# A change to a kernel

A Trainium2 kernel in raw Bass. Each change is traced through the code before it is run; then its result is given, and at the end why.

## The inputs

From the reference program:

~~~python
D_MODEL = 1024
BATCH = 1
SEQ = 512
DEPTH = 1
DEC_BATCH = 8
DEC_SEQ = 1
PAST_LEN = 1024
PAGE_SIZE = 128
MIX_WIDTH = D_MODEL
CONV_CH = MIX_WIDTH // 2
CONV_K = 31
HEAD_DIM = 64
N_HEADS = (MIX_WIDTH - CONV_CH) // HEAD_DIM
N_KV = 2
GQA_R = N_HEADS // N_KV
ROT_DIM = HEAD_DIM // 4
ROPE_THETA = 500000.0
CMP_LEN = 32
CMP_STRIDE = 16
CMP_HIDDEN = 2 * HEAD_DIM
SEL_BLOCK = 64
N_SEL = 16
WINDOW = 512
Q_BLOCK = 64
D_FF = 4 * D_MODEL
N_IN = 2 * CONV_CH + N_HEADS * HEAD_DIM + 6 * N_KV * HEAD_DIM + 3 * N_HEADS
EPS = 1e-6
NEG = -1e30
kernel_name = 'hymba_conformer_nsa_decode_step'
~~~

The reference program's inputs, by name, type and shape:

~~~text
x_prompt: float32 [1, 512, 1024]
x_sample: float32 [8, 1, 1024]
cache_k_cmp: float32 [1, 80, 128, 2, 64]
cache_v_cmp: float32 [1, 80, 128, 2, 64]
cache_k_sel: float32 [1, 80, 128, 2, 64]
cache_v_sel: float32 [1, 80, 128, 2, 64]
cache_k_win: float32 [1, 8, 512, 2, 64]
cache_v_win: float32 [1, 8, 512, 2, 64]
cache_conv: float32 [1, 8, 30, 512]
page_table: int32 [8, 8]
g_pre_mix: float32 [1, 1024]
w_in: float32 [1, 1024, 2328]
conv_w: float32 [1, 31, 512]
conv_b: float32 [1, 512]
conv_ln_g: float32 [1, 512]
conv_ln_b: float32 [1, 512]
cmp_k_w1: float32 [1, 32, 64, 128]
cmp_k_b1: float32 [1, 128]
cmp_k_w2: float32 [1, 128, 64]
cmp_k_pe: float32 [1, 32, 64]
cmp_v_w1: float32 [1, 32, 64, 128]
cmp_v_b1: float32 [1, 128]
cmp_v_w2: float32 [1, 128, 64]
cmp_v_pe: float32 [1, 32, 64]
w_out: float32 [1, 1024, 1024]
g_post_mix: float32 [1, 1024]
g_pre_ffn: float32 [1, 1024]
w_up: float32 [1, 1024, 4096]
w_down: float32 [1, 4096, 1024]
g_post_ffn: float32 [1, 1024]
~~~

## The kernel

This version passes the check below. Parts that the changes do not touch are left out, as marked.

~~~python
from contextlib import ExitStack
import numpy as np
import concourse.bass as bass
from concourse import mybir
F32 = mybir.dt.float32
F32R = mybir.dt.float32r
BF16 = mybir.dt.bfloat16
I32 = mybir.dt.int32
U32 = mybir.dt.uint32
ALU = mybir.AluOpType
ACT = mybir.ActivationFunctionType
AX = mybir.AxisListType
P = 128
D = 1024
KT = D // P
TP = 512
NS = 8
T = TP + NS
HT = T // 2
QT = TP // P
CH = 512
CT = CH // P
TAPS = 31
HD = 64
NH = 8
G = 2
R = NH // G
PAST = 1024
PAGE = 128
NPG = PAST // PAGE
WIN = 512
STRIDE = 16
NCH_S = PAST // STRIDE
NCH_P = TP // STRIDE
NBLK = PAST // 64
EPS = 1e-6
NEG = -1e30
B_KV, B_Q, B_CK, B_CV, B_OUT, B_FFN = 4, 7, 9, 10, 11, 15
N_BLOCKS = B_FFN + 32
N_Z = 18
BW = KT * 2 * P
V_GPRE, V_CB, V_LG, V_LB, V_GPOST, V_GPRE2, V_GPOST2 = 0, 8, 12, 16, 20, 28, 36
V_B1, V_CW, V_PE = 44, 46, 46 + CT * TAPS
N_VEC = V_PE + 32
C_ID, C_PERM, C_COS, C_SIN = 0, 128, 256, 256 + T
C_MASK = C_SIN + T
C_VIS = C_MASK + 128
C_VISB = C_VIS + 128
C_HM = C_VISB + 128
C_BM = C_HM + 24
C_RS = C_BM + 8
C_EB = C_RS + 64
C_OV = C_EB + 64
C_J = C_OV + 16
C_CI = C_J + 14
C_PAR = C_CI + 2
N_C = C_PAR + 2
ROPE = (1, 0, 1, 0, 1, 0, 1, 1, 1, 1)
TOKSLOT = {0: 0, 1: 1, 2: 2, 4: 3}
UNITS = [(r, g, br, i) for r in range(R) for g in range(G) for br in range(2) for i in range(QT)]
N_UNITS = len(UNITS)
def FILL(u):
    return u // 4 * 17 + u % 4 * 4
def W2E(u):
    return u + 1 + (2 if u >= 3 else 0) + (4 if u >= 7 else 0)
DV_CMAX, DV_WMAX, DV_PN, DV_SMAX, DV_P = 1, 8, 12, 23, 33
DP_PN, DP_IM1, DP_IM2, DP_PT, DP_OT = 1, 2, 3, 4, 5
TV_SUM, TV_XC = 3, 4
TV_NRM = TV_XC + CT + 1
def hymba_step(nc, A):
    ctx = ExitStack()
    with ctx:
        def psum(name):
            return ctx.enter_context(nc.psum_tensor(name, [P, 2, 512], F32))
        def sem(name):
            return ctx.enter_context(nc.semaphore(name))
        def region(*groups):
            out, most = {}, 0
            for group in groups:
                size = 0
                with ExitStack() as scope:
                    for name, shape, dt in group:
                        out[name] = scope.enter_context(nc.sbuf_tensor(name, shape, dt))
                        n = int(np.prod(shape[1:])) * (2 if dt == BF16 else 4)
                        size += -(-n // 32) * 32
                most = max(most, size)
            ctx.enter_context(nc.sbuf_tensor("space_of_" + groups[0][0][0], [P, most // 4], F32))
            return out
        def sb(name, shape, dt=F32):
            return ctx.enter_context(nc.sbuf_tensor(name, shape, dt))
        xT = sb("xT", [P, KT, T])
        wraw = [sb(f"wraw{i}", [P, BW]) for i in range(2)]
        wH = [sb(f"wH{i}", [P, BW], F32R) for i in range(2)]
        wL = [sb(f"wL{i}", [P, BW], F32R) for i in range(2)]
        vec = sb("vec", [P, N_VEC])
        ones = sb("ones", [P, 2, P])
        epsc = sb("epsc", [P, 1])
        zero = sb("zero", [P, 1])
        ident = sb("ident", [P, P])
        sq = [sb(f"sq{i}", [P, T]) for i in range(2)]
        rb = sb("rb", [P, T])
# ... lines 102 to 107 left out
        actH, actL = a["actH"], a["actL"]
# ... lines 109 to 112 left out
        base_pre = [
            ("cst", [P, N_C - C_PERM], F32), ("identb", [P, P], BF16), ("maskb", [P, P], BF16),
            ("uP", [P, CT, TAPS - 1 + TP], F32), ("uS", [P, CT, NS, TAPS], F32), ("yC", [P, CT, T], F32),
            ("qT", [P, R, T], F32), ("kz", [P, 2, G, TP], F32), ("knew", [P, 2, NS], F32),
            ("vtok", [P, 2, QT + 1, P], F32), ("gtok", [P, QT + 1, 24], F32), ("w2", [P, 2, HD], F32),
            ("biasc", [P, 2], F32), ("kcBD", [P, HD], F32), ("vcBD", [P, 2, P], F32),
            ("pt_i", [P, 12], I32), ("idx", [P, 12], U32),
        ]
        ffn = [("hH", [P, 16, T], F32R), ("hL", [P, 16, T], F32R), ("fs", [P, KT, T], F32),
               ("rl0", [P, T], F32), ("rl1", [P, T], F32), ("h20", [P, T], F32), ("h21", [P, T], F32)]
        inproj = [("sg", [P, T], F32), ("zr0", [P, T], F32), ("zr1", [P, T], F32), ("zr2", [P, T], F32),
                  ("t1", [P, T], F32), ("t2", [P, T], F32), ("kf0", [P, T], F32), ("kf1", [P, T], F32),
                  ("ktok", [P, 4, QT + 1, P], F32), ("gT", [24, T], F32),
                  ("wg", [P, KT * 24], F32), ("wgH", [P, KT * 24], F32R), ("wgL", [P, KT * 24], F32R)]
        XW = 324
        cmp_ = [("XH0", [P, KT, XW], F32R), ("XH1", [P, KT, XW], F32R),
                ("XL0", [P, KT, XW], F32R), ("XL1", [P, KT, XW], F32R),
                ("hc0", [P, 320], F32), ("hc1", [P, 320], F32)]
        attn = [("KTb0", [P, 1536], F32), ("KTb1", [P, 1536], F32), ("PT", [P, 832], F32), ("PTn", [8, 128], F32),
# ... lines 132 to 143 left out
        with ExitStack() as pre:
            for name, shape, dt in base_pre:
                out[name] = pre.enter_context(nc.sbuf_tensor(name, shape, dt))
            for group in (inproj, cmp_, attn, tail):
                with ExitStack() as scope:
                    for name, shape, dt in group:
                        out[name] = scope.enter_context(nc.sbuf_tensor(name, shape, dt))
# ... lines 151 to 154 left out
        (sg, zr0, zr1, zr2, t1, t2, kf0, kf1, ktok, gT, wg, wgH, wgL) = (out[n] for n, _, _ in inproj)
        zr, kf = [zr0, zr1, zr2], [kf0, kf1]
        XH, XL = [out["XH0"], out["XH1"]], [out["XL0"], out["XL1"]]
        hc = [out["hc0"], out["hc1"]]
        (KTb0, KTb1, PT, PTn, Ss, Sw, Pd, Sc0, pnT, im1, im2, sb0, tj, tg, gB, nw, dsm, Qc, Qpad, od,
         Pb0, Pb1, Pb2, PTb0, PTb1, Pc0, Pc1, PcT, smc, smx, sms, smr) = (out[n] for n, _, _ in attn)
        KTb, Pb, PTb, Pc = [KTb0, KTb1], [Pb0, Pb1, Pb2], [PTb0, PTb1], [Pc0, Pc1]
        ysm, ac0, ac1, mixT = (out[n] for n, _, _ in tail)
        ac = [ac0, ac1]
        hH, hL, fs, rl0, rl1, h20, h21 = (out[n] for n, _, _ in ffn)
        rl, h2 = [rl0, rl1], [h20, h21]
        def C(c0, n, p0=0, p1=P):
            return cst[p0:p1, c0 - C_PERM:c0 - C_PERM + n]
        PA, PB, PR, PS = psum("PA"), psum("PB"), psum("PR"), psum("PS")
        PZ = [PA, PB]
        s_vec, s_cst, s_x, s_misc, s_wg, s_pt, s_us = (sem(n) for n in (
            "vec_loaded", "const_loaded", "x_loaded", "w2_loaded", "wg_loaded", "pt_loaded", "us_loaded"))
        s_raw = [sem(f"block_loaded{i}") for i in range(2)]
        s_whi, s_split, s_wgs = sem("block_hi"), sem("block_split"), sem("wg_split")
        s_init, s_initd, s_idx = sem("pool_init"), sem("dve_init"), sem("idx_ready")
        s_grp = sem("group_done")
        s_gmm = sem("gates_done")
        s_sq, s_st, s_std, s_rinv = sem("squared"), sem("mean_fed"), sem("std_ready"), sem("rinv_ready")
        s_nt, s_nh, s_nl = sem("norm_tmp"), sem("norm_hi"), sem("norm_lo")
# ... lines 179 to 182 left out
        s_out = sem("stores_done")
# ... lines 184 to 194 left out
        s_cS, s_cX, s_cP, s_cT, s_cE = (sem(n) for n in ("pc_scores", "pc_exp", "pc_probs", "pc_turned", "pc_evac"))
        s_cV = sem("pc_dve")
        s_pei, s_pel, s_pec = sem("xh_zeroed"), sem("xl_zeroed"), sem("pe_col_lo")
        s_tokst = sem("tokens_stored")
        s_S, s_mx, s_ex, s_pn, s_T, s_ev, s_pv, s_oh, s_ol = (sem(n) for n in (
            "att_scores", "att_max", "att_exp", "att_norm", "att_turned", "att_evac", "att_pv", "att_ohi", "att_olo"))
        s_sm = sem("att_small")
        s_tv, s_ta, s_tp = sem("tail_dve"), sem("tail_act"), sem("tail_pe")
        s_evt = sem("tile_evacuated")
        s_res = sem("residual_step")
        s_h2, s_hh, s_hl = sem("h_squared"), sem("h_hi"), sem("h_lo")
        s_fz = sem("fs_zeroed")
        s_y = sem("y_ready")
        block = ctx.enter_context(nc.Block())
        NORMS = range(4)
        A_wblk = A["wblk"]
        @block.sync
        def _(sp):
            sp.dma_start(vec[:, :], A["vecs"]).then_inc(s_vec, 16)
            sp.dma_start(ident[:, :], A["consts"][:, 0:P]).then_inc(s_vec, 16)
            sp.dma_start(xT[:, :, :], A["x_fm"]).then_inc(s_x, 16)
            for b in range(2):
                sp.dma_start(wraw[b][:, :], A_wblk[b]).then_inc(s_raw[b], 16)
            sp.dma_start(cst[:, :], A["consts"][:, P:N_C]).then_inc(s_cst, 16)
            sp.dma_start(uS[:, :, :, :], A["us0"]).then_inc(s_us, 16)
            sp.dma_start(wg[:, :], A["wgate"]).then_inc(s_wg, 16)
            sp.dma_start(w2[:, :, :], A["w2"]).then_inc(s_misc, 16)
            with sp.Fori(0, (N_BLOCKS - 3) // 2) as i:
                for s in range(2):
                    sp.wait_ge(s_split, 2 * i + 1 + s)
                    sp.dma_start(wraw[s][:, :], A_wblk[bass.ds(2 * i + 2 + s, 1)].rearrange("o p n -> (o p) n"))\
                        .then_inc(s_raw[s], 16)
            sp.wait_ge(s_split, N_BLOCKS - 2)
            sp.dma_start(wraw[0][:, :], A_wblk[N_BLOCKS - 1]).then_inc(s_raw[0], 16)
            for k in range(KT):
                sp.wait_ge(s_y, k + 1)
                sp.dma_start(A["y_fm"][:, k, :], xT[:, k, :]).then_inc(s_out, 16)
            sp.wait_ge(s_out, 16 * (KT + 4))
            sp.wait_ge(s_tokst, 16 * 10)
            sp.wait_ge(s_kcd, 16 * 2)
        @block.gpsimd
        def _(pool):
# ... lines 237 to 244 left out
            pool.wait_ge(s_init, 8)
            def split(b, s, raw_count, free_sem=None, free_count=0):
                pool.wait_ge(s_raw[s], raw_count)
                if free_sem is not None:
                    pool.wait_ge(free_sem, free_count)
                pool.tensor_tensor(wH[s][:, :], wraw[s][:, :], zero[:, :].broadcast_to([P, BW]), ALU.add)\
                    .then_inc(s_whi, 1)
                pool.wait_ge(s_whi, b + 1)
                pool.tensor_tensor(wL[s][:, :], wraw[s][:, :], wH[s][:, :].bitcast(F32), ALU.subtract)\
                    .then_inc(s_split, 1)
            split(0, 0, 16)
            split(1, 1, 16)
            pool.wait_ge(s_pt, 16)
            pool.wait_ge(s_cst, 16)
            pool.tensor_scalar(idx[:, 0:4], pt_i[:, 0:4], 8.0, C(C_CI, 1), ALU.mult, ALU.add).then_inc(s_idx, 1)
            pool.tensor_scalar(idx[:, 4:12], pt_i[:, 4:12], 16.0, C(C_CI + 1, 1), ALU.mult, ALU.add)\
                .then_inc(s_idx, 1)
# ... lines 262 to 266 left out
            pool.wait_ge(s_wgs, 1)
            pool.tensor_tensor(wgL[:, :], wg[:, :], wgH[:, :].bitcast(F32), ALU.subtract).then_inc(s_wgs, 1)
            split(8, 0, 16 * 5, s_grp, 14)
            split(9, 1, 16 * 5, s_grp, 16)
# ... lines 271 to 292 left out
            def dec_load(i):
                kv, b = divmod(i, NS)
                pool.indirect_dma_start(rks[i % 2][:, :], None, pools_s[kv],
                                        bass.IndirectOffsetOnAxis(ap=idx[:, 4 + b:5 + b], axis=0))\
                    .then_inc(s_dec[i % 2], 16)
                pool.dma_start(rkw[i % 2][:, :], wins[kv][b]).then_inc(s_dec[i % 2], 16)
            pool.wait_ge(s_xt, FILL(7) + 5)
            dec_load(0)
            dec_load(1)
            split(11, 1, 16 * 6, s_cmm, 4)
            split(12, 0, 16 * 7, s_cmm, 8)
            for i in range(2, 2 * NS):
                if i < NS + 2:
                    pool.wait_ge(s_kt, 3 * (i - 1))
                else:
                    pool.wait_ge(s_dpv, i - NS - 1)
                dec_load(i)
            with pool.Fori(0, (N_BLOCKS - 13) // 2) as i:
                for s in (1, 0):
                    e = 1 - s
                    split(13 + 2 * i + e, s, 16 * (7 + i + e), s_grp, 20 + 4 * i + 2 * e)
        @block.scalar
        def _(act):
            def squares(norm, src, ready=None, first=0, step=1):
                for k in range(KT):
                    n = norm * KT + k
                    if n >= 2:
                        act.wait_ge(s_st, n - 1)
                    if ready is not None:
                        act.wait_ge(ready, first + step * k)
                    act.activation(sq[k % 2][:, :], src[:, k, :], ACT.Square).then_inc(s_sq, 1)
                act.wait_ge(s_st, KT * (norm + 1))
                act.activation(rb[:, :].rearrange("p (a b) -> p a b", a=2), PS[:, :, 0:HT], ACT.Sqrt,
                               bias=epsc[:, :]).then_inc(s_std, 1)
            def norm_hi(norm_split, ring):
                for k in range(KT):
                    n = norm_split * KT + k
                    act.wait_ge(s_nt, n + 1)
                    act.activation(actH[:, k, :], ring[k % 2][:, :], ACT.Copy).then_inc(s_nh, 1)
            act.wait_ge(s_x, 16)
            act.wait_ge(s_init, 8)
            squares(0, xT)
            norm_hi(0, [t1, t2])
            def tok_evac(c):
                act.wait_ge(s_tok, c + 1)
                dst = vtok[:, (c - 3) // 2] if c in (3, 5) else ktok[:, TOKSLOT[c]]
                act.activation(dst[:, 0:QT, :], PS[:, 0, :].rearrange("p (t d) -> p t d", t=QT), ACT.Copy)\
                    .then_inc(s_tokA, 1)
            def store_tok(c):
                act.wait_ge(s_tokA, c + 1)
                act.wait_ge(s_tokD, c + 1)
                src = vtok[:, (c - 3) // 2] if c in (3, 5) else ktok[:, TOKSLOT[c]]
                act.dma_start(A["p_rows"][c].rearrange("(t p) d -> p t d", p=P), src[:, 0:QT, :])\
                    .then_inc(s_kcd if c < 2 else s_tokst, 16)
                dst = A["s_rows"][c] if c < 4 else A["s_win"][c - 4][:, WIN - 1, :]
                act.dma_start(dst, src[0:NS, QT, :]).then_inc(s_tokst, 16)
            def kz_copies(bi, kfi):
                act.wait_ge(s_rope, kfi + 1)
                for g in range(G):
                    h = slice(g * HD, (g + 1) * HD)
                    act.activation(kz[h, bi, g, :], kf[kfi % 2][h, 0:TP], ACT.Copy).then_inc(s_kzc, 1)
                act.activation(knew[:, bi, :], kf[kfi % 2][:, TP:T], ACT.Copy).then_inc(s_kzc, 1)
            act.wait_ge(s_init, 8)
            for n in range(N_Z):
                if n < 8:
                    if n % 2 == 0:
                        act.wait_ge(s_grp, n + 1)
                        if n >= 2:
                            act.wait_ge(s_u, 3 * (n // 2))
                        act.activation(sg[:, :].rearrange("p (a b) -> p a b", a=2), PZ[0][:, :, 0:HT], ACT.Sigmoid)\
                            .then_inc(s_sig, 1)
                else:
                    z = n - 8
                    act.wait_ge(s_grp, n + 1)
                    if z >= 3:
                        if ROPE[z - 3]:
# ... lines 369 to 372 left out
                    act.activation(zr[z % 3][:, :].rearrange("p (a b) -> p a b", a=2), PZ[n % 2][:, :, 0:HT],
                                   ACT.Copy, scale=(HD ** -0.5 if z >= 6 else 1.0)).then_inc(s_z, 1)
                    if z == 4:
                        kz_copies(0, 1)
# ... lines 377 to 384 left out
            act.wait_ge(s_u, 3 * CT)
            act.dma_start(A["pconv"], uP[:, :, TP:TP + TAPS - 1]).then_inc(s_out, 16)
            act.dma_start(A["sconv"], uS[:, :, :, 1:TAPS]).then_inc(s_out, 16)
            for kv in range(2):
                act.dma_start(A["s_win"][kv][:, 0:WIN - 1, :], A["win_rows"][kv][:, 1:WIN, :]).then_inc(s_out, 16)
            def x_evac(f, dst, src):
                act.wait_ge(s_xt, f + 1)
                act.activation(dst, src, ACT.Copy).then_inc(s_xh, 1)
            def gelu(u):
                kv, pr = divmod(u, 4)
                n = 320 if pr == 3 else 256
                act.wait_ge(s_cmm, u + 1)
                act.wait_ge(s_bias, kv + 1)
                if u >= 2:
                    act.wait_ge(s_w2m, u - 1)
                act.activation(hc[u % 2][:, 0:n], PA[:, u % 2, 0:n], ACT.Gelu_apprx_tanh,
                               bias=biasc[:, kv:kv + 1]).then_inc(s_gelu, 1)
            for u in range(8):
                kv, pr = divmod(u, 4)
# ... lines 404 to 418 left out
            for b in range(NS):
                if b >= 2:
                    act.wait_ge(s_sc, b - 1)
                act.wait_ge(s_kt, 3 * b + 1)
                act.activation(KTb[b % 2][:, 0:512], PR[:, 0, :], ACT.Copy).then_inc(s_ktA, 1)
                act.wait_ge(s_kt, 3 * b + 3)
                act.activation(KTb[b % 2][:, 1024:1536], PS[:, 0, :], ACT.Copy).then_inc(s_ktA, 1)
            act.wait_ge(s_sc, NS + 1)
            act.activation(Ss[:, 0:PAST].rearrange("p (a b) -> p a b", a=2), PA[0:64, :, :], ACT.Copy).then_inc(s_dA, 1)
            act.activation(Sw[:, 0:WIN], PB[0:64, 0, :], ACT.Copy).then_inc(s_dA, 1)
            act.wait_ge(s_dV, DV_CMAX)
            act.activation(Sc0[:, 0:63], PB[0:64, 1, 0:63], ACT.Exp, bias=dsm[:, 0:1], accum_out=dsm[:, 1:2])\
# ... lines 431 to 437 left out
            act.wait_ge(s_dP, DP_PT)
            act.activation(PT[:, 0:512], PR[:, 0, :], ACT.Copy).then_inc(s_dA, 1)
            act.wait_ge(s_dpv, NS)
            act.activation(od[:, :].rearrange("p (a b) -> p a b", a=2), PA[0:8, :, :], ACT.Copy).then_inc(s_dA, 1)
            act.wait_ge(s_dP, DP_OT)
            for g in range(G):
# ... lines 444 to 447 left out
            for i in range(QT):
# ... lines 449 to 451 left out
                act.activation(PcT[:, :, i * P:(i + 1) * P],
                               PR[:, i % 2, 0:256].rearrange("p (a q) -> p a q", a=2), ACT.Copy).then_inc(s_cE, 1)
            for s in range(N_UNITS + 2):
                if s < N_UNITS:
# ... lines 456 to 459 left out
                    act.activation(Pb[s % 3][:, 0:(i + 1) * P], PZ[s // 2 % 2][:, s % 2, 0:(i + 1) * P], ACT.Exp,
                                   bias=smx[:, s:s + 1], accum_out=sms[:, s:s + 1]).then_inc(s_ex, 1)
                if s >= 2:
                    u = s - 2
# ... lines 464 to 469 left out
                if s >= 4 and s - 4 >= 15 and (s - 4) % 16 == 15:
                    rr = (s - 4) // 16
                    act.wait_ge(s_pv, 16 * (rr + 1))
                    act.activation(actH[:, CT + rr, 0:TP], PS[:, rr % 2, :], ACT.Copy).then_inc(s_oh, 1)
            act.wait_ge(s_pv, N_UNITS)
            act.activation(actH[:, KT - 1, 0:TP], PS[:, 1, :], ACT.Copy).then_inc(s_oh, 1)
            for t in range(CT):
                act.wait_ge(s_tv, TV_XC + t)
                if t >= 2:
                    act.wait_ge(s_tp, t)
                act.activation(sq[t % 2][:, :], yC[:, t, :], ACT.Square).then_inc(s_ta, 1)
            act.wait_ge(s_tp, 1 + CT)
            act.activation(rb[:, :].rearrange("p (a b) -> p a b", a=2), PR[:, :, 0:HT], ACT.Sqrt, bias=epsc[:, :])\
                .then_inc(s_ta, 1)
            for t in range(CT):
                act.wait_ge(s_tv, TV_NRM + t)
                if t >= 2:
                    act.wait_ge(s_tv, TV_NRM + CT + t - 2)
                act.activation(ac[t % 2][:, :], yC[:, t, :], ACT.Silu, scale=vec[:, V_LG + t:V_LG + t + 1],
                               bias=vec[:, V_LB + t:V_LB + t + 1]).then_inc(s_ta, 1)
                act.wait_ge(s_ta, CT + 2 + 2 * t)
                act.activation(actH[:, t, :], ac[t % 2][:, :], ACT.Copy).then_inc(s_ta, 1)
            squares(1, mixT, s_evt, 1)
            squares(2, xT, s_res, 2, 2)
            norm_hi(1, [ac0, ac1])
            with act.Fori(0, 2) as fh:
                with act.Fori(0, 4) as j:
                    for c in range(4):
                        f = 16 * fh + 4 * j + c
                        act.wait_ge(s_evt, 8 + 24 * fh + 4 * j + c + 1)
                        act.wait_ge(s_hl, f + 1)
                        act.activation(h2[c % 2][:, :], rl[c % 2][:, :], ACT.Square).then_inc(s_h2, 1)
                        act.wait_ge(s_h2, f + 1)
                        act.activation(hH[:, bass.ds(4 * j + c, 1), :].rearrange("p o t -> p (o t)"),
                                       h2[c % 2][:, :], ACT.Copy).then_inc(s_hh, 1)
            squares(3, fs, s_evt, 8 + 48 - 8 + 1)
        @block.vector
        def _(dve):
            def chain(ins, sm, n):
                ins.then_inc(sm, 1)
                dve.wait_ge(sm, n)
            def rinv(norm):
                dve.wait_ge(s_std, norm + 1)
                dve.reciprocal(rb[:, :], rb[:, :]).then_inc(s_rinv, 1)
                dve.wait_ge(s_rinv, norm + 1)
            def norm_apply(norm_split, g0, ring):
                for k in range(KT + 1):
                    if k < KT:
                        n = norm_split * KT + k
                        if k >= 2:
                            dve.wait_ge(s_nl, n - 1)
                        dve.scalar_tensor_tensor(out=ring[k % 2][:, :], in0=xT[:, k, :],
                                                 scalar=vec[:, g0 + k:g0 + k + 1], in1=rb[:, :],
                                                 op0=ALU.mult, op1=ALU.mult).then_inc(s_nt, 1)
                    if k >= 1:
                        n = norm_split * KT + k - 1
                        dve.wait_ge(s_nh, n + 1)
                        dve.tensor_tensor(actL[:, k - 1, :], ring[(k - 1) % 2][:, :],
                                          actH[:, k - 1, :].bitcast(F32), ALU.subtract).then_inc(s_nl, 1)
            dve.wait_ge(s_vec, 32)
            rinv(0)
# ... lines 531 to 539 left out
            def conv(t, n):
                for _ in range(n):
# ... lines 542 to 546 left out
                    for hf in range(2):
# ... lines 548 to 551 left out
                        else:
                            dve.wait_ge(s_tap, last[t, hf])
                            ins = dve.scalar_tensor_tensor(out=dst, in0=src, scalar=w, in1=dst, op0=ALU.mult,
                                                           op1=ALU.add)
                        ins.then_inc(s_tap, 1)
                        steps[0] += 1
                        last[t, hf] = steps[0]
            nrope = [0]
            def rope(z):
# ... lines 561 to 563 left out
                if j >= 1:
                    dve.wait_ge(s_rope, j)
                dve.tensor_tensor(t1[:, :], zr[z % 3][:, :], C(C_COS, T), ALU.mult).then_inc(s_t1, 1)
                dve.wait_ge(s_rot, j + 1)
                dve.tensor_tensor(t2[:, :].rearrange("p (a b) -> p a b", a=2), PR[:, :, 0:HT],
                                  C(C_SIN, T).rearrange("p (a b) -> p a b", a=2), ALU.mult).then_inc(s_rot2, 1)
                dve.wait_ge(s_t1, j + 1)
                dve.wait_ge(s_rot2, j + 1)
# ... lines 572 to 575 left out
                else:
                    dst = qT[:, j - 3, :]
                dve.tensor_tensor(dst, t1[:, :], t2[:, :], ALU.add).then_inc(s_rope, 1)
            def tok_evac_s(c):
                dve.wait_ge(s_tok, c + 1)
                dst = vtok[0:NS, (c - 3) // 2] if c in (3, 5) else ktok[0:NS, TOKSLOT[c]]
                dve.tensor_copy(dst[:, QT, :], PS[0:NS, 1, 0:P]).then_inc(s_tokD, 1)
            for n in range(N_Z + 2):
                if n < 8:
# ... lines 585 to 677 left out
            def v(ins):
                ins.then_inc(s_dV, 1)
                nv[0] += 1
                dve.wait_ge(s_dV, nv[0])
# ... lines 682 to 742 left out
            def cv(ins):
                ins.then_inc(s_cV, 1)
                nc_[0] += 1
                dve.wait_ge(s_cV, nc_[0])
# ... lines 747 to 768 left out
            for s in range(N_UNITS + 1):
# ... lines 770 to 774 left out
                if s >= 1:
# ... lines 776 to 779 left out
                    dve.wait_ge(s_sm, 2 * u + 1)
                    dve.reciprocal(smr[:, u:u + 1], sms[:, u:u + 1]).then_inc(s_sm, 1)
                    dve.wait_ge(s_sm, 2 * u + 2)
                    gc = 8 * (1 + br) + g * R + r
                    dve.tensor_scalar(Pb[u % 3][:, 0:(i + 1) * P], Pb[u % 3][:, 0:(i + 1) * P], smr[:, u:u + 1],
                                      gtok[:, i, gc:gc + 1], ALU.mult, ALU.mult).then_inc(s_pn, 1)
                if s >= 4 and s - 4 >= 15 and (s - 4) % 16 == 15:
                    rr = (s - 4) // 16
                    dve.wait_ge(s_oh, rr + 1)
                    dve.tensor_tensor(actL[:, CT + rr, 0:TP], PS[:, rr % 2, :], actH[:, CT + rr, 0:TP].bitcast(F32),
                                      ALU.subtract).then_inc(s_ol, 1)
            dve.wait_ge(s_oh, R)
            dve.tensor_tensor(actL[:, KT - 1, 0:TP], PS[:, 1, :], actH[:, KT - 1, 0:TP].bitcast(F32), ALU.subtract)\
                .then_inc(s_ol, 1)
            tv = [0]
            def tvi(ins, wait=True):
                ins.then_inc(s_tv, 1)
                tv[0] += 1
                if wait:
                    dve.wait_ge(s_tv, tv[0])
# ... lines 800 to 806 left out
            for t in range(CT):
                y3 = yC[:, t, :].rearrange("p (a b) -> p a b", a=2)
                tvi(dve.tensor_tensor(y3, y3, PS[:, :, 0:HT], ALU.subtract), wait=False)
            assert tv[0] == TV_XC - 1 + CT
            dve.wait_ge(s_ta, CT + 1)
            tvi(dve.reciprocal(rb[:, :], rb[:, :]))
            for t in range(CT):
                tvi(dve.tensor_tensor(yC[:, t, :], yC[:, t, :], rb[:, :], ALU.mult), wait=False)
            assert tv[0] == TV_NRM - 1 + CT
            for t in range(CT):
                dve.wait_ge(s_ta, CT + 1 + 2 * (t + 1))
                tvi(dve.tensor_tensor(actL[:, t, :], ac[t % 2][:, :], actH[:, t, :].bitcast(F32), ALU.subtract),
                    wait=False)
            dve.wait_ge(s_tv, tv[0])
            def evac(k, dst):
                dve.wait_ge(s_grp, N_Z + k + 1)
                dve.tensor_copy(dst.rearrange("p (a b) -> p a b", a=2), PZ[k % 2][:, :, 0:HT]).then_inc(s_evt, 1)
            for k in range(KT):
                evac(k, mixT[:, k, :])
            def residual(i, src, g0):
                for k in range(KT):
                    dve.scalar_tensor_tensor(out=src[:, k, :], in0=src[:, k, :], scalar=vec[:, g0 + k:g0 + k + 1],
                                             in1=rb[:, :], op0=ALU.mult, op1=ALU.mult).then_inc(s_res, 1)
                    dve.wait_ge(s_res, 2 * KT + k + 1 if i else 2 * k + 1)
                    ins = dve.tensor_tensor(xT[:, k, :], xT[:, k, :], src[:, k, :], ALU.add)
                    ins.then_inc(s_y if i else s_res, 1)
            dve.wait_ge(s_evt, KT)
            rinv(1)
            residual(0, mixT, V_GPOST)
            dve.wait_ge(s_res, 2 * KT)
            rinv(2)
            norm_apply(1, V_GPRE2, [ac0, ac1])
            dve.wait_ge(s_nl, 2 * KT)
            dve.wait_ge(s_out, 16 * 4)
            for hf in range(2):
                dve.memset(fs[:, 4 * hf:4 * hf + 4, :], 0.0).then_inc(s_hl, 1)
            dve.wait_ge(s_hl, 2)
            GB = 26
            with dve.Fori(0, 2) as fh:
                with dve.Fori(0, 4) as j:
                    for c in range(4):
                        dve.wait_ge(s_grp, GB + 32 * fh + 4 * j + c + 1)
                        dve.tensor_scalar(rl[c % 2][:, :].rearrange("p (a b) -> p a b", a=2), PZ[c % 2][:, :, 0:HT],
                                          0.0, None, ALU.max).then_inc(s_evt, 1)
                        dve.wait_ge(s_hh, 16 * fh + 4 * j + c + 1)
                        dve.tensor_tensor(hL[:, bass.ds(4 * j + c, 1), :].rearrange("p o t -> p (o t)"),
                                          h2[c % 2][:, :],
                                          hH[:, bass.ds(4 * j + c, 1), :].rearrange("p o t -> p (o t)").bitcast(F32),
                                          ALU.subtract).then_inc(s_hl, 1)
                with dve.Fori(0, 4) as mp:
                    dve.wait_ge(s_evt, 24 * fh + 24)
                    for c in range(2):
                        dve.wait_ge(s_grp, GB + 32 * fh + 16 + 4 * mp + 2 + c + 1)
                        f3 = fs[:, bass.ds(2 * mp + c, 1), :].rearrange("p o (a b) -> p (o a) b", a=2)
                        dve.tensor_tensor(f3, f3, PZ[c % 2][:, :, 0:HT], ALU.add).then_inc(s_evt, 1)
            dve.wait_ge(s_evt, 8 + 48)
            rinv(3)
            residual(1, fs, V_GPOST2)
        @block.tensor
        def _(pe):
            def feed_mean(norm, ready_sem, ready0, o, dst, tiles):
                for k in range(tiles):
                    pe.wait_ge(ready_sem, ready0 + k + 1)
                    for hf in range(2):
                        mm = pe.matmul(dst[:, hf, 0:HT], ones[:, o, :], sq[k % 2][:, hf * HT:(hf + 1) * HT],
                                       start=(k == 0), stop=(k == tiles - 1))
                    mm.then_inc(s_tp if norm is None else s_st, 1)
            def group(s, c, pz, src_h, src_l, k0=0, first=True, last=True, nk=KT):
                for hf in range(2):
                    cols = slice(hf * HT, (hf + 1) * HT)
                    for k in range(nk):
                        w = slice(k * 2 * P + c * P, k * 2 * P + (c + 1) * P)
                        for i, (W_, X_) in enumerate(((wH, src_h), (wH, src_l), (wL, src_h))):
                            mm = pe.matmul(pz[:, hf, 0:HT], W_[s][:, w], X_[:, k0 + k, cols],
                                           start=(first and k == 0 and i == 0),
                                           stop=(last and k == nk - 1 and i == 2))
                mm.then_inc(s_grp, 1)
            pe.wait_ge(s_init, 8)
            feed_mean(0, s_sq, 0, 0, PS, KT)
            def rot(z, j):
                pe.wait_ge(s_z, z + 1)
                if j == 0:
                    pe.wait_ge(s_cst, 16)
                else:
                    pe.wait_ge(s_rot2, j)
                for hf in range(2):
                    mm = pe.matmul(PR[:, hf, 0:HT], C(C_PERM, P), zr[z % 3][:, hf * HT:(hf + 1) * HT],
                                   start=True, stop=True)
                mm.then_inc(s_rot, 1)
            def turn_tok(c):
# ... lines 897 to 906 left out
                for t in range(QT):
                    pe.transpose(PS[:, 0, t * P:(t + 1) * P], src[:, t * P:(t + 1) * P], ident[:, :])
                pe.transpose(PS[0:NS, 1, 0:P], src[:, TP:T], ident[:, :]).then_inc(s_tok, 1)
            pe.wait_ge(s_vec, 32)
            pe.wait_ge(s_rinv, 1)
            pe.wait_ge(s_nl, KT)
            for n in range(N_Z):
                b, c = divmod(n, 2)
                pe.wait_ge(s_split, b + 1)
                if 2 <= n < 10:
                    if n % 2 == 0:
# ... lines 918 to 968 left out
            def cmp_mm(u):
                kv, pr = divmod(u, 4)
                N = (258, 256, 256, 320)[pr]
# ... lines 972 to 1035 left out
            def key_scores(b):
                pe.wait_ge(s_ktA, 2 * b + 2)
                pe.wait_ge(s_ktD, b + 1)
                if b == 0:
                    pe.wait_ge(s_q, 6)
                    pe.wait_ge(s_w2e, W2E(7))
                q = Qpad[:, b * 64:(b + 1) * 64]
                f, l = b == 0, b == NS - 1
                pe.matmul(PA[0:64, 0, :], q, KTb[b % 2][:, 0:512], start=f, stop=l)
                pe.matmul(PA[0:64, 1, :], q, KTb[b % 2][:, 512:1024], start=f, stop=l)
                pe.matmul(PB[0:64, 0, :], q, KTb[b % 2][:, 1024:1536], start=f, stop=l)
                pe.matmul(PB[0:64, 1, 0:64], q, kcS[:, b * 64:(b + 1) * 64], start=f, stop=l).then_inc(s_sc, 1)
# ... lines 1048 to 1093 left out
            def pc_scores(i):
                for r in range(R):
                    mm = pe.matmul(PZ[i // 2][:, i % 2, r * 64:(r + 1) * 64], qT[:, r, i * P:(i + 1) * P], kcBD[:, :],
                                   start=True, stop=True)
                mm.then_inc(s_cS, 1)
            def pc_turn(i):
                pe.wait_ge(s_cV, 9 * i + 9)
                if i >= 2:
                    pe.wait_ge(s_cE, i - 1)
                for rp in range(2):
                    mm = pe.transpose(PR[:, i % 2, rp * P:(rp + 1) * P], Pc[i % 2][:, rp * P:(rp + 1) * P], ident[:, :])
                mm.then_inc(s_cT, 1)
# ... lines 1106 to 1150 left out
            pe.wait_ge(s_ev, N_UNITS)
            feed_mean(None, s_ta, 0, 1, PR, CT)
            pe.wait_ge(s_tv, TV_NRM - 1 + 2 * CT)
            pe.wait_ge(s_ex, N_UNITS)
            for k in range(KT):
                b = B_OUT + k // 2
                pe.wait_ge(s_split, b + 1)
                if k >= 2:
                    pe.wait_ge(s_evt, k - 1)
                group(b % 2, k % 2, PZ[k % 2], actH, actL)
            feed_mean(1, s_sq, KT, 0, PS, KT)
            pe.wait_ge(s_std, 2)
            feed_mean(2, s_sq, 2 * KT, 0, PS, KT)
            pe.wait_ge(s_nl, 2 * KT)
            pe.wait_ge(s_evt, KT)
            with pe.Fori(0, 2) as fh:
                with pe.Fori(0, 4) as j:
                    for q in range(2):
                        s = (B_FFN + q) % 2
                        pe.wait_ge(s_split, B_FFN + 16 * fh + 2 * j + q + 1)
                        for c in range(2):
                            pe.wait_ge(s_evt, 24 * fh + 4 * j + 2 * q + c + 7)
                            group(s, c, PZ[c], actH, actL)
                with pe.Fori(0, 4) as mp:
                    pe.wait_ge(s_hl, 16 * fh + 18)
                    for q in range(2):
                        s = (B_FFN + q) % 2
                        pe.wait_ge(s_split, B_FFN + 16 * fh + 8 + 2 * mp + q + 1)
                        for c in range(2):
                            if q == 0:
                                pe.wait_ge(s_evt, 24 * fh + 16 + 2 * mp + c + 7)
                            group(s, c, PZ[c], hH, hL, q * KT, q == 0, q == 1)
            feed_mean(3, s_sq, 3 * KT, 0, PS, KT)
def kernel(**inputs):
    import concourse.bacc as bacc
    from concourse.bass_utils import run_bass_kernel_spmd
    x = {n: np.asarray(v) for n, v in inputs.items()}
    f32 = np.float32
    def tiles(w):
        return w.reshape(-1, P, w.shape[-1]).transpose(1, 0, 2)
    def fm(v):
        return v.reshape(-1, P).T
    def chunks(n):
        return x[n].reshape(-1, STRIDE, G, HD).transpose(0, 2, 1, 3).reshape(-1, STRIDE * P)
# ... lines 1195 to 1209 left out
    for fh in range(2):
# ... lines 1211 to 1243 left out
    def rows(m):
        return np.concatenate([m, np.zeros((P - m.shape[0], m.shape[1]))], 0).astype(f32)
    same = (r64[:, None] // 4 == r64[None, :] // 4)
    consts = np.concatenate(
        [np.eye(P), perm, cos, sin, mask, vis, np.where(vis, 0, NEG),
         rows(r64[:, None] % 8 == np.arange(24)[None, :] % 8), rows(r64[:, None] // 8 == np.arange(8)[None, :]),
         rows(same), rows(np.arange(8)[:, None] == r64[None, :] // 8), rows(ov),
         rows(np.tile(np.arange(1, 15), (64, 1))), np.stack([p % 8, p % 16, p // 8 % 2 == 0, p // 8 % 2 == 1], 1)], 1).astype(f32)
# ... lines 1252 to 1258 left out
    ins = {"wblk": wblk, "wgate": wgate, "vecs": vecs, "consts": consts, "x_fm": tiles(xs.T), "us0": us0,
           "w2": np.stack([x["cmp_k_w2"][0], x["cmp_v_w2"][0]], 1), "pt_rep": pt_rep,
           "pool_kc": chunks("cache_k_cmp"), "pool_vc": chunks("cache_v_cmp"),
           "pool_ks": x["cache_k_sel"].reshape(-1, 1024), "pool_vs": x["cache_v_sel"].reshape(-1, 1024),
           "cwk": x["cache_k_win"].reshape(NS, WIN, P), "cwv": x["cache_v_win"].reshape(NS, WIN, P)}
# ... lines 1264 to 1272 left out
    for name, v in ins.items():
        v = np.ascontiguousarray(v)
        arrays[name + "_dram"] = v
        A[name] = nc.dram_tensor(name + "_dram", v.shape, mybir.dt.from_np(v.dtype), kind="ExternalInput").ap()
    for name, shape in outs.items():
        A[name] = nc.dram_tensor(name + "_dram", shape, F32, kind="ExternalOutput").ap()
# ... lines 1279 to 1293 left out
~~~

## The check

Each version is built for the chip and then run in the instruction-level simulator with its race detector on. The run must end, and the outputs must be finite and agree with the reference within bounds. A version can fail by a data race, a semaphore race, a deadlock, NaN or inf, wrong values, a read of memory that it has not written, or a refusal by the build. The simulator fills memory that was never written with NaN and refuses most reads of bytes that still belong to an earlier tile.

## Change 1, to the kernel above

~~~diff
--- before.py
+++ after.py
@@ -119,6 +119,7 @@
             ("pt_i", [P, 12], I32), ("idx", [P, 12], U32),
         ]
         ffn = [("hH", [P, 16, T], F32R), ("hL", [P, 16, T], F32R), ("fs", [P, KT, T], F32),
+               ("r2", [P, T], F32), ("r4", [P, T], F32),
                ("rl0", [P, T], F32), ("rl1", [P, T], F32), ("h20", [P, T], F32), ("h21", [P, T], F32)]
         inproj = [("sg", [P, T], F32), ("zr0", [P, T], F32), ("zr1", [P, T], F32), ("zr2", [P, T], F32),
                   ("t1", [P, T], F32), ("t2", [P, T], F32), ("kf0", [P, T], F32), ("kf1", [P, T], F32),
@@ -161,7 +162,7 @@
         KTb, Pb, PTb, Pc = [KTb0, KTb1], [Pb0, Pb1, Pb2], [PTb0, PTb1], [Pc0, Pc1]
         ysm, ac0, ac1, mixT = (out[n] for n, _, _ in tail)
         ac = [ac0, ac1]
-        hH, hL, fs, rl0, rl1, h20, h21 = (out[n] for n, _, _ in ffn)
+        hH, hL, fs, r2, r4, rl0, rl1, h20, h21 = (out[n] for n, _, _ in ffn)
         rl, h2 = [rl0, rl1], [h20, h21]
         def C(c0, n, p0=0, p1=P):
             return cst[p0:p1, c0 - C_PERM:c0 - C_PERM + n]
@@ -201,7 +202,8 @@
         s_sm = sem("att_small")
         s_tv, s_ta, s_tp = sem("tail_dve"), sem("tail_act"), sem("tail_pe")
         s_evt = sem("tile_evacuated")
-        s_res = sem("residual_step")
+        s_scaled, s_res = sem("branch_scaled"), sem("residual_added")
+        s_r = sem("mlp_scale_step")
         s_h2, s_hh, s_hl = sem("h_squared"), sem("h_hi"), sem("h_lo")
         s_fz = sem("fs_zeroed")
         s_y = sem("y_ready")
@@ -307,10 +309,20 @@
                 else:
                     pool.wait_ge(s_dpv, i - NS - 1)
                 dec_load(i)
-            with pool.Fori(0, (N_BLOCKS - 13) // 2) as i:
+            split(13, 1, 16 * 7, s_grp, 20)
+            split(14, 0, 16 * 8, s_grp, 22)
+            split(15, 1, 16 * 8, s_grp, 24)
+            for k in range(KT):
+                pool.wait_ge(s_scaled, k + 1)
+                pool.tensor_tensor(xT[:, k, :], xT[:, k, :], mixT[:, k, :], ALU.add).then_inc(s_res, 1)
+            split(16, 0, 16 * 9, s_grp, 26)
+            with pool.Fori(2, (N_BLOCKS - 13) // 2) as i:
                 for s in (1, 0):
                     e = 1 - s
                     split(13 + 2 * i + e, s, 16 * (7 + i + e), s_grp, 20 + 4 * i + 2 * e)
+            for k in range(KT):
+                pool.wait_ge(s_scaled, KT + k + 1)
+                pool.tensor_tensor(xT[:, k, :], xT[:, k, :], fs[:, k, :], ALU.add).then_inc(s_y, 1)
         @block.scalar
         def _(act):
             def squares(norm, src, ready=None, first=0, step=1):
@@ -321,6 +333,8 @@
                     if ready is not None:
                         act.wait_ge(ready, first + step * k)
                     act.activation(sq[k % 2][:, :], src[:, k, :], ACT.Square).then_inc(s_sq, 1)
+                root(norm)
+            def root(norm):
                 act.wait_ge(s_st, KT * (norm + 1))
                 act.activation(rb[:, :].rearrange("p (a b) -> p a b", a=2), PS[:, :, 0:HT], ACT.Sqrt,
                                bias=epsc[:, :]).then_inc(s_std, 1)
@@ -489,9 +503,17 @@
                                bias=vec[:, V_LB + t:V_LB + t + 1]).then_inc(s_ta, 1)
                 act.wait_ge(s_ta, CT + 2 + 2 * t)
                 act.activation(actH[:, t, :], ac[t % 2][:, :], ACT.Copy).then_inc(s_ta, 1)
-            squares(1, mixT, s_evt, 1)
-            squares(2, xT, s_res, 2, 2)
-            norm_hi(1, [ac0, ac1])
+            for k in range(KT):
+                act.wait_ge(s_grp, N_Z + k + 1)
+                act.wait_ge(s_st, KT + k - 1)
+                act.activation(sq[k % 2][:, :].rearrange("p (a b) -> p a b", a=2), PZ[k % 2][:, :, 0:HT], ACT.Square)\
+                    .then_inc(s_sq, 1)
+            root(1)
+            for k in range(KT):
+                act.wait_ge(s_res, k + 1)
+                act.activation(actH[:, k, :], xT[:, k, :], ACT.Copy, scale=vec[:, V_GPRE2 + k:V_GPRE2 + k + 1])\
+                    .then_inc(s_nh, 1)
+            squares(2, xT)
             with act.Fori(0, 2) as fh:
                 with act.Fori(0, 4) as j:
                     for c in range(4):
@@ -502,7 +524,13 @@
                         act.wait_ge(s_h2, f + 1)
                         act.activation(hH[:, bass.ds(4 * j + c, 1), :].rearrange("p o t -> p (o t)"),
                                        h2[c % 2][:, :], ACT.Copy).then_inc(s_hh, 1)
-            squares(3, fs, s_evt, 8 + 48 - 8 + 1)
+            for k in range(KT):
+                act.wait_ge(s_evt, 8 + 48 - 8 + k + 1)
+                if k >= 2:
+                    act.wait_ge(s_st, 3 * KT + k - 1)
+                act.activation(sq[k % 2][:, :], fs[:, k, :], ACT.Square).then_inc(s_sq, 1)
+            act.wait_ge(s_r, 3)
+            act.activation(rb[:, :], rb[:, :], ACT.Sqrt, bias=epsc[:, :]).then_inc(s_std, 1)
         @block.vector
         def _(dve):
             def chain(ins, sm, n):
@@ -818,29 +846,33 @@
                 tvi(dve.tensor_tensor(actL[:, t, :], ac[t % 2][:, :], actH[:, t, :].bitcast(F32), ALU.subtract),
                     wait=False)
             dve.wait_ge(s_tv, tv[0])
-            def evac(k, dst):
+            for k in range(KT):
                 dve.wait_ge(s_grp, N_Z + k + 1)
-                dve.tensor_copy(dst.rearrange("p (a b) -> p a b", a=2), PZ[k % 2][:, :, 0:HT]).then_inc(s_evt, 1)
-            for k in range(KT):
-                evac(k, mixT[:, k, :])
-            def residual(i, src, g0):
-                for k in range(KT):
-                    dve.scalar_tensor_tensor(out=src[:, k, :], in0=src[:, k, :], scalar=vec[:, g0 + k:g0 + k + 1],
-                                             in1=rb[:, :], op0=ALU.mult, op1=ALU.mult).then_inc(s_res, 1)
-                    dve.wait_ge(s_res, 2 * KT + k + 1 if i else 2 * k + 1)
-                    ins = dve.tensor_tensor(xT[:, k, :], xT[:, k, :], src[:, k, :], ALU.add)
-                    ins.then_inc(s_y if i else s_res, 1)
+                dve.tensor_scalar(mixT[:, k, :].rearrange("p (a b) -> p a b", a=2), PZ[k % 2][:, :, 0:HT],
+                                  vec[:, V_GPOST + k:V_GPOST + k + 1], None, ALU.mult).then_inc(s_evt, 1)
             dve.wait_ge(s_evt, KT)
             rinv(1)
-            residual(0, mixT, V_GPOST)
-            dve.wait_ge(s_res, 2 * KT)
-            rinv(2)
-            norm_apply(1, V_GPRE2, [ac0, ac1])
+            for k in range(KT + 1):
+                if k < KT:
+                    dve.tensor_tensor(mixT[:, k, :], mixT[:, k, :], rb[:, :], ALU.mult).then_inc(s_scaled, 1)
+                if k >= 1:
+                    dve.wait_ge(s_nh, KT + k)
+                    dve.scalar_tensor_tensor(out=actL[:, k - 1, :], in0=xT[:, k - 1, :],
+                                             scalar=vec[:, V_GPRE2 + k - 1:V_GPRE2 + k],
+                                             in1=actH[:, k - 1, :].bitcast(F32), op0=ALU.mult, op1=ALU.subtract)\
+                        .then_inc(s_nl, 1)
+            dve.wait_ge(s_out, 16 * 4)
             dve.wait_ge(s_nl, 2 * KT)
-            dve.wait_ge(s_out, 16 * 4)
             for hf in range(2):
                 dve.memset(fs[:, 4 * hf:4 * hf + 4, :], 0.0).then_inc(s_hl, 1)
             dve.wait_ge(s_hl, 2)
+            dve.wait_ge(s_std, 3)
+            dve.tensor_tensor(r4[:, :], rb[:, :], rb[:, :], ALU.mult).then_inc(s_r, 1)
+            dve.wait_ge(s_r, 1)
+            dve.reciprocal(r2[:, :], r4[:, :]).then_inc(s_r, 1)
+            dve.wait_ge(s_r, 2)
+            dve.tensor_tensor(r4[:, :], r2[:, :], r2[:, :], ALU.mult).then_inc(s_rinv, 1)
+            dve.wait_ge(s_rinv, 3)
             GB = 26
             with dve.Fori(0, 2) as fh:
                 with dve.Fori(0, 4) as j:
@@ -860,10 +892,23 @@
                         f3 = fs[:, bass.ds(2 * mp + c, 1), :].rearrange("p o (a b) -> p (o a) b", a=2)
                         dve.tensor_tensor(f3, f3, PZ[c % 2][:, :, 0:HT], ALU.add).then_inc(s_evt, 1)
             dve.wait_ge(s_evt, 8 + 48)
+            dve.wait_ge(s_st, 4 * KT)
+            dve.tensor_tensor(rb[:, :].rearrange("p (a b) -> p a b", a=2), PS[:, :, 0:HT],
+                              r4[:, :].rearrange("p (a b) -> p a b", a=2), ALU.mult).then_inc(s_r, 1)
             rinv(3)
-            residual(1, fs, V_GPOST2)
+            dve.tensor_tensor(rb[:, :], rb[:, :], r2[:, :], ALU.mult).then_inc(s_r, 1)
+            dve.wait_ge(s_r, 4)
+            for k in range(KT):
+                dve.scalar_tensor_tensor(out=fs[:, k, :], in0=fs[:, k, :], scalar=vec[:, V_GPOST2 + k:V_GPOST2 + k + 1],
+                                         in1=rb[:, :], op0=ALU.mult, op1=ALU.mult).then_inc(s_scaled, 1)
         @block.tensor
         def _(pe):
+            def feed_tile(n):
+                pe.wait_ge(s_sq, n + 1)
+                for hf in range(2):
+                    mm = pe.matmul(PS[:, hf, 0:HT], ones[:, 0, :], sq[n % 2][:, hf * HT:(hf + 1) * HT],
+                                   start=(n % KT == 0), stop=(n % KT == KT - 1))
+                mm.then_inc(s_st, 1)
             def feed_mean(norm, ready_sem, ready0, o, dst, tiles):
                 for k in range(tiles):
                     pe.wait_ge(ready_sem, ready0 + k + 1)
@@ -880,6 +925,15 @@
                             mm = pe.matmul(pz[:, hf, 0:HT], W_[s][:, w], X_[:, k0 + k, cols],
                                            start=(first and k == 0 and i == 0),
                                            stop=(last and k == nk - 1 and i == 2))
+                mm.then_inc(s_grp, 1)
+            def first_group(s, pz):
+                for k in range(KT):
+                    pe.wait_ge(s_nl, KT + k + 1)
+                    for i, (W_, X_) in enumerate(((wH, actH), (wH, actL), (wL, actH))):
+                        for hf in range(2):
+                            mm = pe.matmul(pz[:, hf, 0:HT], W_[s][:, k * 2 * P:k * 2 * P + P],
+                                           X_[:, k, hf * HT:(hf + 1) * HT],
+                                           start=(k == 0 and i == 0), stop=(k == KT - 1 and i == 2))
                 mm.then_inc(s_grp, 1)
             pe.wait_ge(s_init, 8)
             feed_mean(0, s_sq, 0, 0, PS, KT)
@@ -1157,30 +1211,42 @@
                 pe.wait_ge(s_split, b + 1)
                 if k >= 2:
                     pe.wait_ge(s_evt, k - 1)
+                    pe.wait_ge(s_sq, KT + k - 1)
                 group(b % 2, k % 2, PZ[k % 2], actH, actL)
-            feed_mean(1, s_sq, KT, 0, PS, KT)
-            pe.wait_ge(s_std, 2)
-            feed_mean(2, s_sq, 2 * KT, 0, PS, KT)
-            pe.wait_ge(s_nl, 2 * KT)
+                if k >= 1:
+                    feed_tile(KT + k - 1)
+            feed_tile(2 * KT - 1)
             pe.wait_ge(s_evt, KT)
-            with pe.Fori(0, 2) as fh:
-                with pe.Fori(0, 4) as j:
+            for fh in range(2):
+                for q in range(2):
+                    pe.wait_ge(s_split, B_FFN + 16 * fh + q + 1)
+                    for c in range(2):
+                        pe.wait_ge(s_evt, 24 * fh + 2 * q + c + 7)
+                        if fh == 0 and q == 0 and c == 0:
+                            first_group(B_FFN % 2, PZ[0])
+                        else:
+                            group((B_FFN + q) % 2, c, PZ[c], actH, actL)
+                if fh == 0:
+                    for k in range(KT):
+                        feed_tile(2 * KT + k)
+                with pe.Fori(1, 4) as j:
                     for q in range(2):
-                        s = (B_FFN + q) % 2
                         pe.wait_ge(s_split, B_FFN + 16 * fh + 2 * j + q + 1)
                         for c in range(2):
                             pe.wait_ge(s_evt, 24 * fh + 4 * j + 2 * q + c + 7)
-                            group(s, c, PZ[c], actH, actL)
+                            group((B_FFN + q) % 2, c, PZ[c], actH, actL)
                 with pe.Fori(0, 4) as mp:
-                    pe.wait_ge(s_hl, 16 * fh + 18)
                     for q in range(2):
                         s = (B_FFN + q) % 2
                         pe.wait_ge(s_split, B_FFN + 16 * fh + 8 + 2 * mp + q + 1)
+                        pe.wait_ge(s_hl, 16 * fh + 8 * q + 10)
                         for c in range(2):
                             if q == 0:
                                 pe.wait_ge(s_evt, 24 * fh + 16 + 2 * mp + c + 7)
                             group(s, c, PZ[c], hH, hL, q * KT, q == 0, q == 1)
-            feed_mean(3, s_sq, 3 * KT, 0, PS, KT)
+            pe.wait_ge(s_rinv, 3)
+            for k in range(KT):
+                feed_tile(3 * KT + k)
 def kernel(**inputs):
     import concourse.bacc as bacc
     from concourse.bass_utils import run_bass_kernel_spmd
~~~

### Trace

1. Hunks in order.
 - `ffn` gains `r2`, `r4` ([P, T] F32), and the unpacking names them.
 - `s_res` is redefined, `s_scaled` and `s_r` are new.
 - Pool: splits 13 to 16 leave the loop, eight adds into `xT` sit between splits 15 and 16, the loop starts at 2, and eight final adds raise `s_y`.
 - ACT: `root` is factored out; mix squares read `PZ`; `actH` is `xT` times the gain; `squares(2, xT)` follows; the last norm is rewritten.
 - DVE: the evacuation applies `V_GPOST`; scaling and `actL` are interleaved; an `r4`/`r2` block precedes the MLP loop; the end is rewritten.
 - PE: `feed_tile` and `first_group` are new; out-projection and MLP loops are reordered; `s_hl` waits are split by q.

2. Space. Old `ffn` is 2*33280 + 16640 + 4*2080 = 91520 bytes; the new one is 95680. `base_pre` adds to 52608 with 32-byte padding, and `cmp_` to 41472 + 2560 = 44032, so that chain already takes 96640. If the region is sized by its longest group, nothing grows; the lines that place it are left out. The first writes of `r2` and `r4` follow `dve.wait_ge(s_nl, 2 * KT)`, after mixT's last reader.

3. Pool splits. Block 13 uses slot 1, seventh load, `16 * 7`, and replaces block 11, whose groups end at `s_grp` 20. Blocks 14, 15, 16 give 8/22, 8/24, 9/26. The loop at i=2 gives block 17, `16 * 9`, 28; at i=16 its last is block 46. These agree with the old formula. The adds before split 16 need only the out-projection and norm 1, and `first_group` uses block 15, already split. No cycle arises here.

4. Mix squares. Does `sq` get overwritten early? For k=2 the wait is `s_st` >= 9, the feed of n=8 from the same slot; k=0 follows ACT's earlier `act.wait_ge(s_tp, 1 + CT)`. `PZ` reuse is held by `pe.wait_ge(s_sq, KT + k - 1)` together with `s_evt`. PS is free because PE waited on `s_tv` 16, past the mean subtraction.

5. The mix tile has two readers: ACT `PZ[k % 2][:, :, 0:HT]`, and DVE's `tensor_scalar` on the same banks, both released by `s_grp` 18+k+1. Nothing orders one reader after the other. The Trainium skill, on the PSUM page, says that ScalarE and VectorE reading one bank and quadrant at once also collide. Neither read changes bytes, so whether the detector counts a pair of reads is not shown. This is a possible fault.

6. Scaling chain. `rinv(1)` needs `s_std` 2. DVE scales mixT[k], Pool waits `s_scaled` k+1 and adds, ACT waits `s_res` k+1 and writes `actH`, and DVE waits `s_nh` KT+k for actL[k-1]. Counts begin at 8 after norm 0, so `s_nh` 9 meets k=1 and `s_nl` reaches 16. Old `actH` readers were finished: `s_st` 16 follows the last out-projection group on PE, whose matmuls complete in order. Root 1's read of PS precedes feed 16 through `s_std` 2, `rinv(1)` and `s_nl`.

7. The algebra. ReLU squared is homogeneous of degree two, so the deferred factor is r2 = 1/rb². mean(fs²) * r4, then sqrt, reciprocal and times r2, gives the post-norm. Values look consistent. `s_r` runs 1, 2, 3, 4 and `s_rinv` 2, 3, 4, matching their waits.

8. Can the r4 block be reached and passed? After its memsets DVE executes `dve.wait_ge(s_std, 3)`, and only after that the MLP loop, where `rl` is written with `.then_inc(s_evt, 1)`. Thus DVE holds `s_evt` at 8 (the eight mix evacuations) until `s_std` is 3.

9. Who raises `s_std` to 3? `root(1)` gave 2. The third comes from `squares(2, xT)`, whose `root(2)` waits `s_st` >= 24. Tiles 16 to 23 are fed only by `feed_tile(2 * KT + k)` on PE. Even the third square, n=18, needs `s_st` 17, so ACT stops after two squares.

10. Where are those feeds? `if fh == 0:` stands at the level of `for q in range(2):`, so it runs after both q trips. At fh=0:
 - q=0, c=0: `s_evt` >= 7, held; `first_group` runs once `s_nl` reaches 16.
 - q=0, c=1: `s_evt` >= 8, held; group runs; `s_grp` is 28.
 - q=1, c=0: `pe.wait_ge(s_evt, 24 * fh + 2 * q + c + 7)` asks for 9.
 Nine is the evacuation of the first MLP tile, from DVE's loop.

11. Could another increment supply the ninth? The printed increments of `s_evt` are DVE's mix evacuation, the `rl` tensor_scalar and the down-projection add. The out-projection's `pe.wait_ge(s_evt, k - 1)`, first used at k=2 for one evacuation, and DVE's `s_evt` >= 8 after eight mixes show that the count begins at zero before the tail. The later two are both behind `s_std` 3.

12. The cycle is closed: PE waits for `s_evt` 9 from DVE; DVE waits for `s_std` 3 from ACT; ACT waits for `s_st` 17, then 24, from PE. The old program had none of this, because `feed_mean(2, ...)` preceded all MLP groups. Each engine runs its own stream in order, so no schedule can lift a feed past the wait.

13. Remaining places. `s_hl` waits 10 and 18 match two memsets plus 8 or 16 tiles. Down waits 23 and 24 match the bank's last evacuation. `pe.wait_ge(s_rinv, 3)` orders the last feeds after root 2's read of PS. The final adds follow `s_scaled` 9 to 16. `ACT.Copy` with a per-partition scale fits the ScalarE page's pointer operand; its handling by the builder is not shown.

14. Weighing: the three-way wait is met on every schedule after two MLP groups; the pair of reads in step 5 comes earlier but is only possible as a reported fault. The forecast is a hang with PE, DVE and ACT waiting on one another.

Verdict before the run: it deadlocks (chance of passing: 3 in 100).

### Result

The version failed with a data race.

~~~text
PsumBankConflict: PSUM bank conflict (core 0): Activation READ(PA) and the earlier DVE READ(PA) both use PSUM bank 0, partitions 0-31, and nothing orders them: the earlier instruction is DVE instruction #740 and engine Activation is only synchronized with DVE instructions through #739.
Prior Instruction I-2803 : DVE TensorScalarPtr wait:S[group_done]>=19 out=[dt.float32@mixT_set:[[4160, 128], [1, 520]]] in=[dt.float32@PA_set:[[1024, 128], [512, 2], [1, 260]], dt.float32@vec_set+20:[[202, 128], [1, 1]]] op0=AluOpType.mult reverse0=False op1=AluOpType.bypass reverse1=False apply_transpose=False is_tensor_scalar_addr=False is_scalar_tensor_tensor=False is_tensor_tensor_scan=False negate_second_output=False  update:S[tile_evacuated]++1
Current Instruction I-1126 : ACT Activation wait:S[mean_fed]>=7 out=[dt.float32@sq0_set:[[520, 128], [1, 520]]] in=[dt.float32@PA_set:[[1024, 128], [512, 2], [1, 260]], 0, 1, 0] func=ActivationFunctionType.Square  update:S[squared]++1
~~~

## Trying a fix

Step 5 found this: DVE #740, mixT's TensorScalarPtr after `group_done` >= 19, and ACT's Square after `mean_fed` >= 7 both read PA, bank 0. DVE should wait for that tile's `s_sq`. Steps 8 to 12's cycle also stands; the feeds belong after q == 0.

~~~diff
--- before.py
+++ after.py
@@ -849,4 +849,5 @@
             for k in range(KT):
                 dve.wait_ge(s_grp, N_Z + k + 1)
+                dve.wait_ge(s_sq, KT + k + 1)
                 dve.tensor_scalar(mixT[:, k, :].rearrange("p (a b) -> p a b", a=2), PZ[k % 2][:, :, 0:HT],
                                   vec[:, V_GPOST + k:V_GPOST + k + 1], None, ALU.mult).then_inc(s_evt, 1)
@@ -1227,7 +1228,7 @@
                         else:
                             group((B_FFN + q) % 2, c, PZ[c], actH, actL)
-                if fh == 0:
-                    for k in range(KT):
-                        feed_tile(2 * KT + k)
+                    if fh == 0 and q == 0:
+                        for k in range(KT):
+                            feed_tile(2 * KT + k)
                 with pe.Fori(1, 4) as j:
                     for q in range(2):
~~~

`s_sq` 9 to 16 puts each ACT read before the DVE read; ACT needs no mix evacuation for tile k, so no cycle arises. After q == 0 PE has needed only `s_evt` 8 and `s_nl` 16, so the feeds reach `s_st` 24, then `s_std` 3, and DVE enters its loop. The counts of all semaphores stay the same. The main risk is a later race over reused space, or a left-out line, which the first fault hid. Chance of passing: 83 in 100.

The patched version passed the check.

The run confirms the added wait and the moved feeds together; neither hunk was run alone, so neither is proven by itself, and the patched version was not run on a chip. By the code it cures both faults. It gives up the overlap of the two reads, and the q == 1 groups now follow eight feeds. ACT could instead wait for `s_evt` k + 1. The forecast's "needed only `s_evt` 8 and `s_nl` 16" omits `s_split` 16.

## Why change 1 failed

The rule is on the Trainium skill's PSUM page: ScalarE and VectorE may not access one bank and quadrant at once, read against read included. A shared release by `s_grp` gives no order between the two readers. The earlier kernel was safe because ACT squared `mixT`, after `s_evt`.

The second fault's rule is that a wait must not stand before the work that its own increment depends on. There, `feed_mean(2, ...)` ran before all MLP groups.

On a chip the first fault would do harm too, if the reads overlap (not run): the page states that colliding reads mostly return wrong data and raise `PSUM_COLLISION`.

The trace in hindsight. Step 5 found the exact pair, then closed it as "a possible fault" with "Neither read changes bytes". The page that the step cites counts read against read as a collision. No wait orders the pair on any schedule, and it comes before the MLP loop. Step 14 therefore ranked it wrongly, putting the later hang first.

Steps 8 to 12 hold on recount. The hang itself was not run, as the conflict stopped the check first. The patched version does not have it: its `feed_tile(2 * KT + k)` calls come before the first wait for `s_evt` 9.

To carry over. When a change lets two engines access one PSUM bank and quadrant, reads included, look for a wait that orders the two accesses. A shared release from the matmul's semaphore does not, and under this check an unordered pair counts as certain, ahead of a hang met later.
